# A change to a kernel

A Trainium2 kernel in raw Bass. Each change is traced through the code before it is run; then its result is given, and at the end why.

## The inputs

From the reference program:

~~~python
D_MODEL = 1024
BATCH = 1
SEQ = 256
DEPTH = 2
DEC_BATCH = 8
DEC_SEQ = 4
PAST_LEN = 2048
PAGE_SIZE = 128
N_MIXERS = 2
N_MLSTM_LAYERS = (DEPTH + 1) // 2
N_CMLP_LAYERS = DEPTH // 2
MLSTM_PROJ = 2
MLSTM_INNER = MLSTM_PROJ * D_MODEL
MLSTM_HEADS = 4
MLSTM_HEAD_DIM = MLSTM_INNER // MLSTM_HEADS
QKV_BLOCK = 4
N_QKV_BLOCKS = MLSTM_INNER // QKV_BLOCK
CONV_WIDTH = 4
MLSTM_CHUNK = 64
STAB_INIT = -1e30
CMLP_CHUNK = 128
CMLP_HIDDEN = 4 * D_MODEL
CMLP_HALF = CMLP_HIDDEN // 2
CMLP_GROUPS = 8
CMLP_GROUP_DIM = CMLP_HALF // CMLP_GROUPS
MOE_GROUPS = 4
MOE_EXPERTS_PER_GROUP = 8
MOE_TOP_GROUPS = 1
MOE_TOP_K = 2
MOE_HIDDEN = 512
kernel_name = 'mlstm_gmlp_hier_moe_decoder_step'
~~~

The reference program's inputs, by name, type and shape:

~~~text
x_prompt: float32 [1, 256, 1024]
x_sample: float32 [8, 4, 1024]
state_mlstm_C: float32 [1, 8, 4, 512, 512]
state_mlstm_n: float32 [1, 8, 4, 512]
state_mlstm_m: float32 [1, 8, 4]
state_mlstm_conv: float32 [1, 8, 3, 2048]
norm_mix: float32 [2, 1024]
norm_ffn: float32 [2, 1024]
norm_final: float32 [1024]
mlstm_w_up: float32 [1, 1024, 4096]
mlstm_conv_w: float32 [1, 4, 2048]
mlstm_conv_b: float32 [1, 2048]
mlstm_w_q: float32 [1, 512, 4, 4]
mlstm_w_k: float32 [1, 512, 4, 4]
mlstm_w_v: float32 [1, 512, 4, 4]
mlstm_w_ig: float32 [1, 6144, 4]
mlstm_b_ig: float32 [1, 4]
mlstm_w_fg: float32 [1, 6144, 4]
mlstm_b_fg: float32 [1, 4]
mlstm_skip: float32 [1, 2048]
mlstm_hn_w: float32 [1, 4, 512]
mlstm_w_down: float32 [1, 2048, 1024]
cmlp_w_in: float32 [1, 1024, 4096]
cmlp_b_in: float32 [1, 4096]
cmlp_ln_w: float32 [1, 2048]
cmlp_ln_b: float32 [1, 2048]
cmlp_w_s: float32 [1, 8, 128, 128]
cmlp_b_s: float32 [1, 8, 128]
cmlp_w_out: float32 [1, 2048, 1024]
cmlp_b_out: float32 [1, 1024]
moe_w_rg: float32 [2, 1024, 4]
moe_b_rg: float32 [2, 4]
moe_w_re: float32 [2, 4, 1024, 8]
moe_b_re: float32 [2, 4, 8]
moe_w_gate: float32 [2, 4, 8, 1024, 512]
moe_w_up: float32 [2, 4, 8, 1024, 512]
moe_w_down: float32 [2, 4, 8, 512, 1024]
~~~

## The kernel

This version passes the check below. Parts that the changes do not touch are left out, as marked.

~~~python
from contextlib import ExitStack
import concourse.bass as bass
from concourse import mybir
F32 = mybir.dt.float32
BF16 = mybir.dt.bfloat16
I32 = mybir.dt.int32
ALU = mybir.AluOpType
ACT = mybir.ActivationFunctionType
AX = mybir.AxisListType
P = 128
D = 1024
KD = D // P
NPROMPT = 256
NB = 8
SB = 4
NS = NB * SB
NT = NPROMPT + NS
TOK = [(0, 128), (128, 128), (256, NS)]
INNER = 2048
KI = INNER // P
H = 4
DH = INNER // H
MH = DH // P
XE = 3 + NPROMPT + NB * 7
XS = 3 + NPROMPT
KSCALE = DH ** -0.5
G = 4
EPG = 8
NE = G * EPG
# ... lines 30 to 34 left out
QUADS = NE // 4
# ... lines 36 to 46 left out
PAGE = 4096
# ... lines 48 to 53 stand in the diff
KEYS = ((5, 6, 4), (3, 0, 3))
# ... lines 55 to 61 stand in the diff
    with ExitStack() as ctx:
# ... lines 63 to 65 left out
        def s(name):
            if name not in sems:
                sems[name] = ctx.enter_context(nc.semaphore("s_" + name))
            return sems[name]
        def at(t, off, *dims):
            n = 1
            for d in dims:
                n *= d
            v = t[:, off:off + n]
            if len(dims) == 1:
                return v
            if len(dims) == 2:
                return v.rearrange("p (a b) -> p a b", b=dims[1])
            return v.rearrange("p (a b c) -> p a b c", b=dims[1], c=dims[2])
        B = [ctx.enter_context(nc.psum_tensor(f"bank{i}", [P, 512], F32)) for i in range(8)]
        xT = sb("xT", [P, KD, NT])
        hT = sb("hT", [P, KD, NT])
        ident = sb("ident", [P, P])
# ... lines 84 to 86 left out
        gpk = sb("gpk", [P, 2, KD])
# ... lines 88 to 90 left out
        rbias = sb("rbias", [P, 2, 36])
# ... lines 92 to 100 left out
        xss, xstd, xrstd = small[:, 20:23], small[:, 23:26], small[:, 26:29]
# ... lines 102 to 108 left out
        after = ring0 + RING * PAGE
# ... lines 110 to 120 left out
        m0 = arena[0:4, 15296:15296 + NB]
        gb = arena[0:4, 15304:15306]
# ... lines 123 to 129 left out
        qtok = at(arena, after + 2048, DH)
        qs = at(arena, after + 4096, MH, P)
        hhp = [at(arena, after + h * 1024, 2, DH) for h in range(H)]
        hhs = [at(arena, 9648 + h * MH * NT, DH) for h in range(H)]
        zs = at(arena, 4608, KI, NT)
        xtok = at(arena, 9648, 3, D)
# ... lines 136 to 139 left out
        raw_vec = at(arena, after + 1536, 2, P)
        raw_conv = at(arena, after + 1792, INNER)
        high = ring[:, 3:6, :].rearrange("p a b -> p (a b)")
        bd = at(high, 0, 3, KI, P)
        z1 = at(arena, after + 4608, 2, DH)
        snum = at(high, 1024, DH)
        wk8 = at(high, 0, 512).bitcast(BF16).rearrange("p (a d) -> p a d", a=2)
        v8 = at(high, 512, 512).bitcast(BF16).rearrange("p (a d) -> p a d", a=2)
# ... lines 148 to 154 stand in the diff
        gt = at(high, 6144, 10, NT)
        stw = at(high, 9216, 416)
        ew = at(high, 9632, 416)
        ctmp = at(high, 9216, 2, 315)
        cv27 = at(high, 9216, KI, 27)
        qz = at(high, 10048, MH, NT)
        fw = at(arena, after + 5632, 48, 8)
        fwt = at(arena, after + 6016, 48, 8)
        row_of_block = at(arena, after + 6400, 4, P)
        wqkv = at(high, 10048 + 576, 4, 48)
        kscaled = at(high, 10816, 4, KI)
        kq = at(high, 10880, MH, 4, KI)
        acol = at(high, 11136, MH, KI)
        nraw = at(high, 11200, 512)
        cst = at(high, 11200, 2, DH)
# ... lines 170 to 260 left out
        def _(sp):
            def load(key, j, src, dst=None):
                slot, _ = place[key, j]
                sp.dma_start(page(key, j) if dst is None else dst, src).then_inc(s(f"page_landed{slot}"), 16)
# ... lines 265 to 272 left out
            def load_state(q):
                sp.dma_start(cview(q), state(A["state_mlstm_C"], q)).then_inc(s(f"c_landed{q % 6}"), 16)
            for j, (t0, n) in enumerate(TOK):
                src = A["x_prompt"][0, t0:t0 + n, :] if j < 2 else A["x_sample"].rearrange("b s n -> (b s) n")
                sp.dma_start(xtok[0:n, j, :], src).then_inc(s("x_landed" if j else "x_landed0"), 16)
            def load_rows(name, n):
                c0 = V[name]
                half, r0 = (0, c0) if c0 < 128 else (1, c0 - 128)
                a = A[name]
                flat = a if len(a.shape) == 1 else a.rearrange({2: "a b -> (a b)", 3: "a b c -> (a b c)"}[len(a.shape)])
                return sp.dma_start(raw_vec[r0:r0 + n, half, :], flat.rearrange("(r p) -> r p", p=P))
# ... lines 284 to 288 left out
            def get(dst, src):
                sp.dma_start(dst, src, allow_slow_non_contiguous=True).then_inc(s("raw_landed"), 16)
            for n, name in enumerate(("mlstm_w_q", "mlstm_w_k", "mlstm_w_v")):
                get(raw_qkv[16 * n:16 * n + 16], A[name][0].rearrange("(m n) c d -> m (n c d)", m=KI))
            for n, name in enumerate(("mlstm_w_ig", "mlstm_w_fg")):
                get(raw_if[0:48, n, :], A[name][0].rearrange("(t p) h -> t (p h)", p=P))
            get(raw_re[0:64], A["moe_w_re"].rearrange("i g (k p) e -> (i g k) (p e)", p=P))
# ... lines 296 to 312 stand in the diff
                sp.wait_ge(s("xm_mm"), 4 * (q // 2 + 2))
                load_state(q)
            for q in range(NB * H + 1):
# ... lines 316 to 318 left out
                if q > 0:
# ... lines 320 to 323 left out
                    elif r % 2 == 1:
                        load_z((r - 27) // 2)
            sp.wait_ge(s("nums_mm"), H)
            sp.wait_ge(s("cv_stored"), 128)
# ... lines 328 to 334 left out
            def experts(L, base):
# ... lines 336 to 342 left out
                def load_page(n, turn, expert, first=False):
                    slot, dst = expert_page(n)
# ... lines 345 to 358 left out
                    src = (gate, gate, up, up, down, down)[n % 6]
# ... lines 360 to 371 left out
            for j in range(8):
# ... lines 373 to 378 left out
                if j == 3:
                    sp.wait_ge(s("moe_add"), last * (2 * KD) + 2 * KD)
                    sp.dma_start(raw_ws, A["cmlp_w_s"][0].rearrange("g t s -> t g s")).then_inc(s("ws_landed"), 16)
# ... lines 382 to 384 left out
            for j in range(4):
                sp.wait_ge(s("in_mm"), 4 * (j + 3))
                load("out", j, w_out[:, :, 256 * j:256 * j + 256], k16(page("out", j)))
                if j == 1:
                    sp.wait_ge(s("vtok_mm"), 12)
                    for n, name in enumerate(("cmlp_ln_w", "cmlp_ln_b")):
                        sp.dma_start(lnwb[:, n, :], A[name].to_broadcast([P, INNER])).then_inc(s("ln_landed"), 16)
            last = experts(1, last + 1)
            sp.wait_ge(s("gu_mm"), last * 4 + 3)
            sp.dma_start(gfinal, A["norm_final"].rearrange("(o d) -> o d", o=1).to_broadcast([P, D])) \
                .then_inc(s("gpk_landed"), 16)
# ... lines 396 to 403 left out
        def _(pool):
# ... lines 405 to 414 left out
            keep(ident[:], [[-1, P]], 0, 1, 1.0, ALU.not_equal).then_inc(s("consts"), 1)
# ... lines 416 to 429 left out
            for n in range(3):
                for i in range(4):
# ... lines 432 to 434 left out
                    pool.tensor_tensor(
                        component if n < 2 else block, w.unsqueeze(2).to_broadcast([P, KI, 32]),
                        bmask[:].unsqueeze(1).to_broadcast([P, KI, 32]), ALU.mult).then_inc(s("bd"), 1)
            pool.wait_ge(s("raw_out"), 8)
            for i in range(4):
                pool.tensor_tensor(
                    bda[:].rearrange("p m (n d) -> p m n d", d=4)[:, :, :, i],
                    acol[:, i, :].unsqueeze(2).to_broadcast([P, KI, 32]),
                    bmask[:].unsqueeze(1).to_broadcast([P, KI, 32]), ALU.mult).then_inc(s("bd"), 1)
            pool.wait_ge(s("xc"), 2 * KI)
            pool.tensor_copy(cv27[:, :, 0:3], xe[:, :, NPROMPT:NPROMPT + 3]).then_inc(s("cv27"), 1)
            pool.tensor_copy(cv27[:, :, 3:27].rearrange("p m (b c) -> p m b c", c=3), sample_view_all(xe, 4)) \
                .then_inc(s("cv27"), 1)
            pool.wait_ge(s("gate_part"), KI)
# ... lines 449 to 454 left out
            pool.wait_ge(s("cv_out"), 1)
            for k in range(4):
                c0, r0 = DH * k, 32 * k
                pool.dma_start(O["conv_p"][0, 0][:, c0:c0 + DH], cvout[r0:r0 + 3]).then_inc(s("cv_stored"), 16)
                pool.dma_start(O["conv_s"][0].rearrange("b c n -> (b c) n")[:, c0:c0 + DH], cvout[r0 + 3:r0 + 27])                     .then_inc(s("cv_stored"), 16)
            pool.wait_ge(s("gates_dve"), 5)
            pool.dma_start(O["m_p"][0].rearrange("o h -> h o"), rows[32:36, NPROMPT - 1:NPROMPT],
                           allow_slow_non_contiguous=True).then_inc(s("m_stored"), 16)
            pool.dma_start(O["m_s"][0].rearrange("b h -> h b"), rows[32:36, NPROMPT + 3:NT:SB],
                           allow_slow_non_contiguous=True).then_inc(s("m_stored"), 16)
# ... lines 465 to 482 left out
            pool.iota(iota32, [[1, NE]], base=0, channel_multiplier=0,
# ... lines 484 to 494 left out
        def _(act):
            def norm(n):
                act.wait_ge(s("ss"), n // 2)
                act.activation(stdv, B[7][:, 0:NT], ACT.Sqrt, bias=eps6, scale=1.0 / D).then_inc(s("std"), 1)
            act.wait_ge(s("consts"), 7)
            act.activation(small[0:1, 60:61], small[0:1, 61:62], ACT.Sqrt)
            for j, (_, n) in enumerate(TOK):
                act.wait_ge(s("x_landed" if j else "x_landed0"), 32 if j else 16)
# ... lines 503 to 508 stand in the diff
                act.activation(xc[:, c, NPROMPT:NT].rearrange("p (b s) -> p b s", s=SB),
                               sample_view(ctmp[:, c % 2, :])[:, :, 0:4], ACT.Silu).then_inc(s("xc"), 1)
# ... lines 511 to 517 stand in the diff
                act.activation(xe[:, m, 3:XS], B[m % 4][:, 0:NPROMPT], ACT.Copy).then_inc(s("xm_out"), 1)
                act.activation(sample_view(xe[:, m, :])[:, :, 3:7],
                               B[m % 4][:, NPROMPT:NT].rearrange("p (b s) -> p b s", s=SB),
                               ACT.Copy).then_inc(s("xm_out"), 1)
                act.activation(xms[:, m, :], B[m % 4][:, NPROMPT:NT], ACT.Copy).then_inc(s("xm_out"), 1)
                if m > 0:
                    silu(m - 1)
            for m in range(4):
                query_out(m)
            silu(KI - 1)
            act.activation(small[0:1, 60:61], small[0:1, 61:62], ACT.Exp)
# ... lines 529 to 534 stand in the diff
            act.activation(gt[0:4, 4, :], gt[0:4, 3, :], ACT.Exp, scale=-1.0).then_inc(s("gates_act"), 1)
# ... lines 536 to 538 left out
            def value_out(h, i):
                j = ORDER[i]
                n = TOK[j][1]
                act.wait_ge(s("v_mm"), 3 * h + i + 1)
                act.activation(values_of(h, j)[0:n], B[VALUES[h > 0][i]][0:n, :], ACT.Copy).then_inc(s("vtok"), 1)
            for m in range(9, 12):
                query_out(m)
# ... lines 546 to 551 stand in the diff
            def by_token(j, n):
# ... lines 553 to 569 left out
            def key_out(h, i):
# ... lines 571 to 573 left out
                act.activation(wks[h % 2][0:n, j, :], B[KEYS[h > 0][i]][0:n, :], ACT.Copy, scale=tm[0:n, j, 8 + h:9 + h]) \
                    .then_inc(s("wk"), 1)
            def spread_out(h, n):
# ... lines 577 to 579 left out
                act.activation((wk8, v8)[n % 2][:, n // 2, :], B[SPREAD[h > 0][n]][:, :], ACT.Copy).then_inc(s("spread_out"), 1)
# ... lines 581 to 586 stand in the diff
                act.wait_ge(s("cp_out"), n + 1)
                act.dma_start(O["C_p"][0, 0, h].rearrange("(p i) v -> i p v", i=MH)[i], cst[:, i % 2, :]) \
                    .then_inc(s(f"cp_stored{i % 2}"), 16)
            def prompt_normaliser_out(h):
# ... lines 591 to 593 left out
                act.activation(nst[:].rearrange("o (p i) -> o p i", i=MH), B[3][0:1, :].rearrange("o (i p) -> o p i", i=MH), ACT.Copy).then_inc(s("np_out"), 1)
                act.wait_ge(s("np_out"), h + 1)
                act.dma_start(O["n_p"][0, :, h, :], nst[:]).then_inc(s("np_stored"), 16)
            def sample_hidden(h):
# ... lines 598 to 614 stand in the diff
            act.activation(decn[:], B[2][0:NB, 384:384 + H], ACT.Exp).then_inc(s("tm"), 1)
# ... lines 616 to 622 stand in the diff
                spread_out(h, 2)
                spread_out(h, 3)
# ... lines 625 to 628 left out
                if more:
                    key_out(h + 1, 2)
                    for i in range(3):
                        value_out(h + 1, i)
                prompt_state_out(h, 1)
                act.wait_ge(s("rden"), h + 1)
                for j in range(2):
                    act.wait_ge(s("num_mm"), 3 * h + 2 + j)
                    act.activation(hhp[h][:, j, :], B[(7, 0)[j]][:, :], ACT.Copy, scale=rden[:, j:j + 1]) \
                        .then_inc(s("hh"), 1)
                if more:
# ... lines 640 to 647 stand in the diff
                    weights(h + 1)
# ... lines 649 to 666 left out
            def moe(L, base):
                for m in range(KD):
# ... lines 669 to 671 left out
                    act.activation(hT[:, m, :], xT[:, m, :], ACT.Square).then_inc(s("sq"), 1)
# ... lines 673 to 691 left out
                def outputs_out(quad):
                    act.wait_ge(s("y_mm"), quad * 2 + 2)
                    for c in range(2):
                        act.activation(ysb[:, c, :], B[4 + c][:, :], ACT.Copy).then_inc(s("y_out"), 1)
# ... lines 696 to 713 left out
            for k in range(KD):
                act.activation(sqx[:, k, :], xT[:, k, :], ACT.Square).then_inc(s("sq"), 1)
            norm(2)
            table_of(ACT.Gelu_apprx_tanh)
            for m in range(2 * KI):
                act.wait_ge(s("in_scaled"), m + 1)
                dst = vT[:, m, :] if m < KI else uT[:, m - KI, :]
# ... lines 721 to 729 left out
            for n, (j, c) in enumerate(((0, 0), (1, 0), (0, 1), (1, 1), (2, 0), (2, 1))):
                m = TOK[j][1]
                act.wait_ge(s("x_tr"), KD + n // 2 + 1)
                act.activation(squares[0:m, n, :] if n < 4 else squares2[0:m, n - 4, :], B[FINAL[j][c]][0:m, :], ACT.Square,
                               accum_out=fss[0:m, 2 * j + c:2 * j + c + 1]).then_inc(s("sq"), 1)
                if n == 3:
                    act.wait_ge(s("rs"), 3)
                    act.activation(fstd[:, 0:2], ftot[:, 0:2], ACT.Sqrt, bias=eps6, scale=1.0 / D).then_inc(s("std"), 1)
            act.wait_ge(s("rs"), 4)
            act.activation(fstd[0:NS, 2:3], ftot[0:NS, 2:3], ACT.Sqrt, bias=eps6[0:NS], scale=1.0 / D) \
                .then_inc(s("std"), 1)
        @block.tensor
        def _(pe):
            mm, tr = pe.matmul, pe.transpose
# ... lines 744 to 749 left out
            def keep_busy(bank, n):
                for _ in range(n):
                    mm(B[bank][:, :], onesb[:], onesb[:, 0:1].to_broadcast([P, 512]), start=True, stop=True)
            pe.wait_ge(s("consts"), 1)
            keep_busy(7, 14)
            pe.wait_ge(s("consts"), 2)
# ... lines 756 to 777 stand in the diff
                for i in range(4):
                    ins = tr(B[7][:, 48 * i:48 * i + 48], raw_qkv[0:48].rearrange("m (p d) -> m p d", d=4)[:, :, i],
                             ident[0:48, 0:48])
                ins.then_inc(s("raw_tr"), 1)
                for n in range(8):
                    ins = tr(B[4][:, 48 * n:48 * n + 48],
                             raw_if[0:48, n // 4, :].rearrange("t (p h) -> t p h", h=4)[:, :, n % 4], ident[0:48, 0:48])
                for i in range(MH):
                    ins = tr(B[4][:, 384 + 32 * i:416 + 32 * i], nraw[0:32, i:DH:MH], ident[0:32, 0:32])
                ins.then_inc(s("raw_tr"), 1)
                for e in range(8):
                    ins = tr(B[5][:, 64 * e:64 * e + 64], raw_re[0:64].rearrange("m (p e) -> m p e", e=8)[:, :, e],
                             ident[0:64, 0:64])
                ins.then_inc(s("raw_tr"), 1)
                for g in range(4):
                    ins = tr(B[6][:, 16 * g:16 * g + 16], raw_rg[0:16].rearrange("m (p g) -> m p g", g=4)[:, :, g],
                             ident[0:16, 0:16])
                for m in range(KI):
                    ins = tr(B[6][:, 64 + 24 * m:88 + 24 * m], raw_conv[0:24, 128 * m:128 * m + 128], ident[0:24, 0:24])
                ins.then_inc(s("raw_tr"), 1)
# ... lines 798 to 814 left out
                        m += 1
# ... lines 816 to 821 stand in the diff
                    pe.wait_ge(s("h_norm"), KD * (n // 2) + k + 1)
                return ready
            def router_behind(L):
                def tile(k):
# ... lines 826 to 828 left out
                    mm(B[7][0:36, 0:NT], wr[:, L, k, :], xT[:, k, :], start=(k == 0), stop=(k == KD - 1),
# ... lines 830 to 840 left out
            def folded_gates():
# ... lines 842 to 847 left out
                ins.then_inc(s("raw_tr"), 1)
            def gate_part(m):
                if m == 0:
                    pe.wait_ge(s("raw_out"), 8)
                pe.wait_ge(s("xm_out"), 3 * m + 3)
                pe.wait_ge(s("xc"), 2 * m + 2)
                mm(B[6][0:8, 0:NT], fw[:, m, :], xc[:, m, :], start=(m == 0), stop=(m == KI - 1), skip_group_check=True)
                mm(B[6][32:40, 0:NPROMPT], fw[:, 32 + m, :], xe[:, m, 3:XS], start=(m == 0), stop=(m == KI - 1),
                   skip_group_check=True)
# ... lines 857 to 868 stand in the diff
                if m < 3:
# ... lines 870 to 881 left out
            def values_by_token(h, i):
                j = ORDER[i]
                t0, t = TOK[j]
                for c in range(MH):
                    m = MH * h + c
                    lhs = xe[:, m, 3 + t0:3 + t0 + t] if j < 2 else xms[:, m, :]
# ... lines 888 to 903 left out
            def keys_by_token(h, i):
                j = ORDER[i]
                t0, t = TOK[j]
# ... lines 907 to 944 left out
            def between(h, b):
                more = h + 1 < H
                if b == 0:
# ... lines 948 to 954 stand in the diff
                    else:
                        pe.wait_ge(s("e_ready"), 3)
# ... lines 957 to 964 stand in the diff
                    keys_by_token(h + 1, 0)
                    pe.wait_ge(s("spread_out"), 4 * h + 4)
                    keys_by_token(h + 1, 1)
                elif b == 2:
# ... lines 969 to 973 left out
                elif b == 3 and more:
# ... lines 975 to 978 left out
                elif b == 4:
                    if more:
                        pe.wait_ge(s("wk"), 3 * h + 5)
                        values_by_token(h + 1, 2)
                        pe.wait_ge(s("vtok"), 3 * h + 3)
                    else:
                        pe.wait_ge(s("spread_out"), 4 * h + 4)
                    prompt_state(h, 1)
                elif b == 5:
                    if more:
                        pe.wait_ge(s("vtok"), 3 * h + 5)
# ... lines 990 to 1002 left out
                elif b == 7:
                    pe.wait_ge(s("hh"), 3 * h + 2)
                    if more:
                        weights(h + 1)
                        pe.wait_ge(s("spread_out"), 4 * h + 5)
                        prompt_normaliser(h)
                        pe.wait_ge(s("spread_out"), 4 * h + 6)
# ... lines 1010 to 1025 left out
            gate_part(KI - 3)
            for m in range(4):
                query(m)
            gate_part(KI - 2)
            for m in range(4, 7):
                query(m)
            gate_part(KI - 1)
# ... lines 1033 to 1036 left out
            pe.wait_ge(s("masks"), 1)
            mm(B[5][0:4, 0:NT], gfold[0:96, 4:8], gt[0:96, 0, :], start=True, stop=True).then_inc(s("gates_pe"), 1)
# ... lines 1039 to 1044 stand in the diff
            pe.wait_ge(s("gates_dve"), 3)
# ... lines 1046 to 1049 left out
            pe.wait_ge(s("qs"), 1)
            for i in range(MH):
                ins = tr(B[7][:, 128 * i:128 * i + 128], qtok[:, 128 * i:128 * i + 128], ident[:])
            ins.then_inc(s("sq_mm"), 1)
            pe.wait_ge(s("head0_dve"), 1)
# ... lines 1055 to 1060 stand in the diff
            weights(0)
            query(15)
            pe.wait_ge(s("vtok"), 1)
# ... lines 1064 to 1066 left out
            for j, (t0, n) in enumerate(TOK):
                tr(B[2][0:n, 128 * j:128 * j + 128], rows[:, t0:t0 + n], ident[:])
            tr(B[2][0:NB, 384:384 + H], catA[0:4, NT:NT + 8], ident[0:4, 0:4]).then_inc(s("gates_pe"), 1)
            wait_query(pe, 15)
            values_by_token(0, 2)
# ... lines 1072 to 1085 stand in the diff
                if h > 0:
# ... lines 1087 to 1089 left out
                for b in range(NB):
# ... lines 1091 to 1095 left out
                    if b % 4 == 0:
                        pe.wait_ge(s("spread_out"), 4 * h + 2 + b // 2)
# ... lines 1098 to 1106 left out
            def hidden(m):
# ... lines 1108 to 1111 left out
                for j, (t0, n) in enumerate(TOK):
                    src = hhp[h][:, j, 128 * i:128 * i + 128] if j < 2 else hhs[h][0:NS, 128 * i:128 * i + 128]
# ... lines 1114 to 1129 left out
            def moe(L, base):
# ... lines 1131 to 1134 left out
                for n in range(6):
                    c, j = divmod(n, 3)
                    t0, t = TOK[j]
# ... lines 1138 to 1267 left out
            def v_by_token(m):
                c = (m - 5) // 4
                if m == 5:
                    pe.wait_ge(s("std"), 2)
# ... lines 1272 to 1293 left out
            def final_rows(m, j):
                t0, t = TOK[j]
                return tr(B[FINAL[j][m // 4]][0:t, 128 * (m % 4):128 * (m % 4) + 128], xT[:, m, t0:t0 + t], ident[:])
            for m in range(KD):
# ... lines 1298 to 1300 left out
                if m % 4 == 3:
                    ins.then_inc(s("x_tr"), 1)
            for m in range(KD):
                ins = final_rows(m, 2)
            ins.then_inc(s("x_tr"), 1)
        @block.vector
        def _(dve):
            chain = [0]
            def link(ins):
                chain[0] += 1
                ins.then_inc(s("dve_chain"), 1)
# ... lines 1312 to 1318 stand in the diff
            dve.wait_ge(s("consts"), 2)
# ... lines 1320 to 1338 stand in the diff
            raw_copies(3, [(wif[:].rearrange("p t n -> p n t"), B[4][:, 0:384].rearrange("p (n t) -> p n t", n=8)),
                           (nT[:], B[4][:, 384:512].rearrange("p (i r) -> p i r", i=MH))])
            raw_copies(4, [(wr[:, i, :, G + EPG * g:G + EPG * g + EPG],
                            B[5][:, :].rearrange("p (e r k) -> p r k e", e=8, r=8)[:, 4 * i + g, :, :])
                           for i in range(2) for g in range(G)])
            dve.wait_ge(s("consts"), 6)
            raw_copies(5, [(wr[:, i, :, 0:G], B[6][:, 0:64].rearrange("p (g i k) -> p i k g", g=4, i=2)[:, i, :, :])
# ... lines 1346 to 1349 left out
            tt(wrk, wrk, vecs[:, V["norm_ffn"]:V["norm_ffn"] + 2 * KD].unsqueeze(2).to_broadcast([P, 2 * KD, 36]),
               ALU.mult).then_inc(s("raw_out"), 1)
            dve.wait_ge(s("consts"), 7)
# ... lines 1353 to 1359 stand in the diff
                for i in range(1, 4):
# ... lines 1361 to 1368 left out
            def places_of_pieces():
                link(dve.memset(spread[0:96], 0.0))
                for half in range(2):
                    token = ident[0:NS, 16 * half:16 * half + 16].rearrange("p (b s) -> p b s", b=4).unsqueeze(2)
                    for a in range(2):
                        to = spread[:, half, a, :].rearrange("p (b c s) -> p b c s", b=4, c=8)
                        for piece, places in enumerate(PIECES[a]):
                            c = to[32 * piece:32 * piece + 32, :, places, :]
                            copy(c, token.to_broadcast([NS, 4, c.shape[2], SB]))
                dve.tensor_reduce(fold, ident[:].rearrange("p (i s) -> p s i", i=4), AX.X, ALU.add).then_inc(s("masks"), 1)
            gi, gf, tmp, lf, ones4, fs, a, ap = (gt[0:4, n, :] for n in (1, 2, 3, 4, 5, 6, 7, 8))
            radd = gt[0:4, 9, :]
            def scan_constants():
                link(dve.memset(ones4, 1.0))
                link(dve.memset(radd, 0.0))
                link(dve.memset(gt[0:4, 5, NPROMPT:NT:SB], 0.0))
# ... lines 1385 to 1396 stand in the diff
                    dve.wait_ge(s("xc"), 2 * m - 2)
# ... lines 1398 to 1403 left out
                ins.then_inc(s("conv"), 1)
# ... lines 1405 to 1417 stand in the diff
            ts(gf, B[5][0:4, 0:NT], gb[:, 1:2], None, ALU.add).then_inc(s("gates_dve"), 1)
            bs = "p (b s) -> p b s"
            def split(h, a):
# ... lines 1421 to 1423 left out
                if h > 0:
                    dve.wait_ge(s(("wk", "vtok")[a]), 3 * h)
                else:
                    dve.wait_ge(s("head0_dve"), 2 - a)
                link(copy(pieces[0:32, a, :], x))
                link(tt(z1[32:64, a, :], x, pieces[0:32, a, :], ALU.subtract))
                link(copy(pieces[32:64, a, :], z1[32:64, a, :]))
                tt(pieces[64:96, a, :], z1[32:64, a, :], pieces[32:64, a, :], ALU.subtract).then_inc(s("pieces"), 1)
            dve.wait_ge(s("v_mm"), 1)
            copy(vts[0], B[VALUES[0][0]][0:NS, :]).then_inc(s("head0_dve"), 1)
# ... lines 1434 to 1439 left out
            link(tt(gt[0:4, 8, NPROMPT:NT:SB], gt[0:4, 8, NPROMPT:NT:SB], m0[:], ALU.max))
# ... lines 1441 to 1459 left out
            def queries(h):
                dve.wait_ge(s("bc_exp"), 2 * h + 2)
                dve.wait_ge(s("qs"), 2)
# ... lines 1463 to 1480 left out
            def denominators(h):
# ... lines 1482 to 1491 left out
                dve.reciprocal(rden[:, 0:2], dden[:, 0:2])
                dve.reciprocal(rden[0:NS, 2:3], dden[0:NS, 2:3]).then_inc(s("rden"), 1)
# ... lines 1494 to 1502 left out
            def head_statistics(h, j):
# ... lines 1504 to 1507 left out
                link(dve.bn_aggr(headmv[0:n, c, :], lnst[0:n]))
# ... lines 1509 to 1516 stand in the diff
                    for i in range(MH):
# ... lines 1518 to 1525 left out
                    elif b in (2, 3, 4) and h > 0:
                        head_statistics(h - 1, b - 2)
                    elif b == 5:
                        denominators(h)
                    elif b == 7:
# ... lines 1531 to 1536 left out
            link(dve.reciprocal(mean, mvsd))
# ... lines 1538 to 1555 left out
            for m in range(KD):
                dve.wait_ge(s("down_mm"), m + 1)
                tt(xT[:, m, :], xT[:, m, :], B[m % 4][:, 0:NT], ALU.add).then_inc(s("down_add"), 1)
            def moe(L, base):
# ... lines 1560 to 1582 left out
                copy(lgT[0:36, :], B[7][0:36, 0:NT]).then_inc(s("lgT"), 1)
# ... lines 1584 to 1590 left out
                dve.reciprocal(rs[0:NS, 2:3], B[6][0:NS, 194:195]).then_inc(s("rs"), 1)
# ... lines 1592 to 1654 left out
                def features(q, j):
                    dve.wait_ge(s("ht_tr"), q * 2 + (j + 1))
                    copy(hxT[:, j, :], B[2][:, 256 * j:256 * j + 256]).then_inc(s("ht"), 1)
# ... lines 1658 to 1677 left out
                def add_outputs(q):
                    for m in range(KD):
                        dve.wait_ge(s("scatter_mm"), q * KD + (m + 1))
                        tt(xT[:, m, :], xT[:, m, :], B[SCATTER[m % 3]][:, 0:NT], ALU.add).then_inc(s("moe_add"), 1)
                def quad(q, buf, first=False):
                    step = q * 9
                    product(q, 0)
                    if first:
                        for n in range(4):
                            dve.wait_ge(s("tokrow_mm"), 4 * L + n + 1)
                            copy(tokrow[:, n, :], B[TOKROW[n]][:, 0:NT]).then_inc(s("tokrow"), 1)
# ... lines 1689 to 1694 left out
                    row_weights(buf, step)
# ... lines 1696 to 1702 stand in the diff
                dve.wait_ge(s("table"), L + 1)
# ... lines 1704 to 1712 left out
            copy(rep[0:4, :].rearrange("p (b s) -> p b s", s=SB), ident[0:4, 0:4].unsqueeze(1).to_broadcast([4, NB, SB])) \
                .then_inc(s("masks"), 1)
            dve.wait_ge(s("std"), 2)
            link(dve.reciprocal(rstd, stdv))
# ... lines 1717 to 1721 left out
            def spatial_weights():
                for n in range(2):
                    dve.wait_ge(s("ws_tr"), n + 1)
                    copy(wsT[:, 4 * n:4 * n + 4, :], B[4 + n][:, :].rearrange("p (g t) -> p g t", g=4)) \
                        .then_inc(s("ws_out"), 1)
            def values(c):
                for j in range(3):
# ... lines 1729 to 1731 left out
                    copy(vtk[0:t, j, 512 * c:512 * c + 512], B[4 + n % 4][0:t, :]).then_inc(s("vtk"), 1)
# ... lines 1733 to 1751 left out
            def mixed(m):
# ... lines 1753 to 1755 left out
                link(tt(mixt[:, 0:256].rearrange("p (j t) -> p j t", j=2), B[4 + m % 4][:, 0:256].rearrange("p (j t) -> p j t", j=2),
                        bsb[:, g, :].unsqueeze(1).to_broadcast([P, 2, P]), ALU.add))
                link(tt(mixt[:, 256:NT].rearrange(bs, s=SB), B[4 + m % 4][:, 256:NT].rearrange(bs, s=SB),
                        bsb[:, g, 0:SB].unsqueeze(1).to_broadcast([P, NB, SB]), ALU.add))
# ... lines 1760 to 1776 left out
            for m in range(KD):
                dve.wait_ge(s("out_mm"), m + 1)
# ... lines 1779 to 1785 stand in the diff
            link(dve.reciprocal(rs[:, 0:2], fstd[:, 0:2]))
            for n in range(6):
                j, c = divmod(n, 2)
                t = TOK[j][1]
                if n == 4:
                    dve.wait_ge(s("std"), 4)
                    link(dve.reciprocal(rs[0:NS, 2:3], fstd[0:NS, 2:3]))
# ... lines 1793 to 1799 left out
_INS = ["x_prompt", "x_sample", "state_mlstm_C", "state_mlstm_n", "state_mlstm_m", "state_mlstm_conv",
        "norm_mix", "norm_ffn", "norm_final", "mlstm_w_up", "mlstm_conv_w", "mlstm_conv_b", "mlstm_w_q", "mlstm_w_k",
        "mlstm_w_v", "mlstm_w_ig", "mlstm_b_ig", "mlstm_w_fg", "mlstm_b_fg", "mlstm_skip", "mlstm_hn_w",
        "mlstm_w_down", "cmlp_w_in", "cmlp_b_in", "cmlp_ln_w", "cmlp_ln_b", "cmlp_w_s", "cmlp_b_s", "cmlp_w_out",
        "cmlp_b_out", "moe_w_rg", "moe_b_rg", "moe_w_re", "moe_b_re", "moe_w_gate", "moe_w_up", "moe_w_down"]
_OUTS = [("y_p", (1, NPROMPT, D)), ("y_s", (NB, SB, D)), ("C_p", (1, 1, H, DH, DH)), ("n_p", (1, 1, H, DH)),
         ("m_p", (1, 1, H)), ("conv_p", (1, 1, 3, INNER)), ("C_s", (1, NB, H, DH, DH)), ("n_s", (1, NB, H, DH)),
# ... lines 1807 to 1813 left out
    arrays, ins, outs = {}, {}, {}
# ... lines 1815 to 1817 left out
        ins[name] = nc.dram_tensor(f"in_{name}", a.shape, _mybir.dt.from_np(a.dtype), kind="ExternalInput").ap()
# ... lines 1819 to 1823 left out
~~~

## The check

Each version is built for the chip and then run in the instruction-level simulator with its race detector on. The run must end, and the outputs must be finite and agree with the reference within bounds. A version can fail by a data race, a semaphore race, a deadlock, NaN or inf, wrong values, a read of memory that it has not written, or a refusal by the build. The simulator fills memory that was never written with NaN and refuses most reads of bytes that still belong to an earlier tile. The race detector takes semaphore waits and drains, with what follows from them, as order. Queue order serves between TensorE's matmuls and transposes, except in the row-tile case below; on another engine it does not order a compute instruction's write after an earlier compute instruction's read, whatever the distance. It also counts as data races, when nothing orders them, two engines on one PSUM bank and 32-partition quadrant, reads included; two matmuls from different row tiles of one tiling mode into one bank and quadrant; and two Pool instructions in which different Q7 cores both read or both write the same 16 partitions, the cores being counted from each operand's start partition. A wait on an engine's compute instruction covers its earlier compute instructions. Most reads of SBUF or PSUM bytes last written under another tensor's name are refused, padding included.

## Change 1, to the kernel above

~~~diff
--- before.py
+++ after.py
@@ -48,6 +48,9 @@
 RING = 6
 NEG = -1.0e30
 ZLAG = 3
+LATE = 8
+GATE_PARTS = {5: (0,), 6: (1,), 7: (2,), 8: (3, 4), 9: (5, 6), **{m: (m - 3,) for m in range(10, KI)}}
+FIRST = (0, 1, 4, 5)
 UPD = (5, 6, 1, 2)
 PIECES = ((slice(0, 3), slice(3, 6), slice(6, 8)), (slice(0, 8, 3), slice(1, 8, 3), slice(2, 8, 3)))
 ORDER = (2, 0, 1)
@@ -55,7 +58,7 @@
 VALUES = ((6, 4, 3), (0, 7, 3))
 Q_DVE = (4, 5, 6, 7, 8)
 Q_ACT = tuple(m for m in range(KI) if m not in Q_DVE)
-SPREAD = ((3, 1, 3, 0), (3, 7, 3, 0))
+SPREAD = ((5, 1, 3, 0), (3, 7, 3, 0))
 STATE = (7, 0, 7, 3)
 EARLIER = 1024.0
 def build(nc, A, O):
@@ -148,7 +151,7 @@
         pieces = at(arena, 16640, 512).bitcast(BF16).rearrange("p (a d) -> p a d", a=2)
         spread = at(arena, 16384, 256).bitcast(BF16).rearrange("p (h a m) -> p h a m", h=2, a=2)
         fold = at(arena, 17152, NS)
-        cvout = at(high, 1024, DH)
+        cvout = at(high, 11200, DH)
         vtoks = [at(arena, after + 5632, 2, DH), at(high, 6144, 3, DH)]
         wks = [at(arena, after + 6656, 3, DH), at(high, 7680, 3, DH)]
         vts = [arena[0:NS, 15872:15872 + DH], vtoks[1][0:NS, 2, :]]
@@ -296,17 +299,19 @@
             get(raw_rg[0:16], A["moe_w_rg"].rearrange("i (k p) g -> (i k) (p g)", p=P))
             get(raw_conv[0:24], A["state_mlstm_conv"][0].rearrange("b c n -> (b c) n"))
             get(nraw[0:32], A["state_mlstm_n"][0].rearrange("b h d -> (b h) d"))
-            get(m0[:], A["state_mlstm_m"][0].rearrange("b h -> h b"))
-            get(gb[:, 0:1], A["mlstm_b_ig"].rearrange("o h -> h o"))
-            get(gb[:, 1:2], A["mlstm_b_fg"].rearrange("o h -> h o"))
-            for i in range(2):
-                get(rbias[:, i, 0:G], A["moe_b_rg"][i:i + 1].to_broadcast([P, G]))
-                get(rbias[:, i, G:36], A["moe_b_re"][i:i + 1].rearrange("o g e -> o (g e)").to_broadcast([P, NE]))
             def load_z(j):
                 load("z", j, w_up[:, :, 2048 + 512 * j:2560 + 512 * j], k8(page("z", j)))
             for j in range(1, 3):
                 load("up", j, w_up[:, :, 512 * j:512 * j + 512], k8(page("up", j)))
-            sp.dma_start(gpk[:], A["norm_ffn"].rearrange("i (p k) -> p i k", k=KD)).then_inc(s("gpk_landed"), 16)
+            def get_late(dst, src):
+                sp.dma_start(dst, src, allow_slow_non_contiguous=True).then_inc(s("gpk_landed"), 16)
+            get_late(m0[:], A["state_mlstm_m"][0].rearrange("b h -> h b"))
+            get_late(gb[:, 0:1], A["mlstm_b_ig"].rearrange("o h -> h o"))
+            get_late(gb[:, 1:2], A["mlstm_b_fg"].rearrange("o h -> h o"))
+            for i in range(2):
+                get_late(rbias[:, i, 0:G], A["moe_b_rg"][i:i + 1].to_broadcast([P, G]))
+                get_late(rbias[:, i, G:36], A["moe_b_re"][i:i + 1].rearrange("o g e -> o (g e)").to_broadcast([P, NE]))
+            get_late(gpk[:], A["norm_ffn"].rearrange("i (p k) -> p i k", k=KD))
             sp.wait_ge(s("xm_mm"), 4)
             load("up", 3, w_up[:, :, 1536:2048], k8(page("up", 3)))
             for q in range(6):
@@ -503,6 +508,9 @@
                 act.activation(xsq[0:n, j, :], xtok[0:n, j, :], ACT.Square, accum_out=xss[0:n, j:j + 1]).then_inc(s("xss"), 1)
             act.wait_ge(s("xss"), 3)
             act.activation(xstd, xss, ACT.Sqrt, bias=eps6, scale=1.0 / D).then_inc(s("std"), 1)
+            for k in range(4, KD):
+                act.wait_ge(s("x_tr"), k + 1)
+                act.activation(xT[:, k, :], B[FIRST[k % 4]][:, 0:NT], ACT.Copy).then_inc(s("xss"), 1)
             def silu(c):
                 act.wait_ge(s("conv"), c + 1)
                 act.activation(xc[:, c, 0:NPROMPT], ctmp[:, c % 2, 0:NPROMPT], ACT.Silu).then_inc(s("xc"), 1)
@@ -511,7 +519,7 @@
             def query_out(m):
                 act.wait_ge(s("q_mm"), m + 1)
                 if m == 0:
-                    act.wait_ge(s("raw_tr"), 5)
+                    act.wait_ge(s("raw_tr"), 6)
                 act.activation(qT[:, m, :], bank_of_query(m)[:, 0:NT], ACT.Copy).then_inc(s("q_act"), 1)
             for m in range(KI):
                 act.wait_ge(s("xm_mm"), m + 1)
@@ -529,6 +537,7 @@
             act.wait_ge(s("gate_part"), KI)
             act.wait_ge(s("consts"), 9)
             act.activation(gt[0:8, 0, :], B[6][0:8, 0:NT], ACT.Copy).then_inc(s("gates_act"), 1)
+            act.wait_ge(s("gpk_landed"), 16 * LATE)
             act.wait_ge(s("gates_pe"), 1)
             act.activation(gt[0:4, 3, :], B[5][0:4, 0:NT], ACT.Abs, bias=gb[:, 1:2]).then_inc(s("gates_act"), 1)
             act.wait_ge(s("gates_act"), 2)
@@ -546,6 +555,8 @@
             act.wait_ge(s("sq_mm"), 1)
             act.activation(qtok, B[7][:, :], ACT.Copy).then_inc(s("qs"), 1)
             act.activation(small[0:1, 60:61], small[0:1, 61:62], ACT.Exp)
+            act.wait_ge(s("cv_tr"), 1)
+            act.activation(cvout, B[2][:, :], ACT.Copy).then_inc(s("cv_out"), 1)
             query_out(12)
             query_out(13)
             value_out(0, 1)
@@ -581,6 +592,8 @@
             def prompt_state_out(h, i):
                 n = MH * h + i
                 act.wait_ge(s("cp_mm"), n + 1)
+                if n == 0:
+                    act.wait_ge(s("cv_stored"), 128)
                 if n >= 2:
                     act.wait_ge(s(f"cp_stored{i % 2}"), 16 * (n // 2))
                 act.activation(cst[:, i % 2, :], B[state_bank(h, i)][:, :], ACT.Copy).then_inc(s("cp_out"), 1)
@@ -598,17 +611,16 @@
                 act.wait_ge(s("nums_mm"), h + 1)
                 act.activation(hhs[h][0:NS], B[7][0:NS, :], ACT.Copy, scale=rden[0:NS, 2:3]).then_inc(s("hh"), 1)
             decays(0)
+            query_out(14)
             act.wait_ge(s("sq_mm"), 2)
             act.activation(qs.rearrange("p i t -> p (i t)"), B[7][:, :], ACT.Copy).then_inc(s("qs"), 1)
+            query_out(15)
             act.wait_ge(s("gates_pe"), 4)
             for j in range(2):
                 act.activation(tm[:, j, 8:12], by_token(j, 3), ACT.Exp).then_inc(s("tm"), 1)
             act.wait_ge(s("tm"), 3)
             key_out(0, 1)
             key_out(0, 2)
-            query_out(14)
-            query_out(15)
-            value_out(0, 2)
             for j, (_, n) in enumerate(TOK):
                 act.activation(tm[0:n, j, 0:4], by_token(j, 0), ACT.Copy).then_inc(s("tm"), 1)
                 act.activation(tm[0:n, j, 4:8], by_token(j, 1), ACT.Exp, scale=-1.0).then_inc(s("tm"), 1)
@@ -616,7 +628,7 @@
             act.wait_ge(s("tm"), 10)
             spread_out(0, 1)
             spread_out(0, 0)
-            act.wait_ge(s("cv_tr"), 1)
+            value_out(0, 2)
             weights(0)
             for h in range(H):
                 more = h + 1 < H
@@ -640,8 +652,6 @@
                     spread_out(h + 1, 0)
                     spread_out(h + 1, 1)
                 act.wait_ge(s("c_mm"), 32 * h + 29)
-                if h == 0:
-                    act.wait_ge(s("cv_stored"), 128)
                 act.activation(snum, B[4][:, :], ACT.Copy).then_inc(s("snum"), 1)
                 if more:
                     decays(h + 1)
@@ -756,22 +766,22 @@
             pe.wait_ge(s("x_landed0"), 16)
             pe.wait_ge(s("x_landed"), 32)
             for k in range(KD):
-                if k >= 2:
-                    pe.wait_ge(s("xT"), k - 1)
+                if k >= 4:
+                    pe.wait_ge(s("xT"), k - 3)
                 for j, (t0, n) in enumerate(TOK):
-                    ins = tr(B[k % 2][:, t0:t0 + n], xtok[0:n, j, 128 * k:128 * k + 128], ident[0:n, 0:n])
+                    ins = tr(B[FIRST[k % 4]][:, t0:t0 + n], xtok[0:n, j, 128 * k:128 * k + 128], ident[0:n, 0:n])
                 ins.then_inc(s("x_tr"), 1)
                 if k == 2:
                     pe.wait_ge(s("gmix_landed"), 16)
-                    tr(B[2][:, 0:16], raw_vec[0:16, 0, :], ident[0:16, 0:16])
-                if k == 6:
+                    tr(B[2][:, 0:16], raw_vec[0:16, 0, :], ident[0:16, 0:16]).then_inc(s("raw_tr"), 1)
+                if k == 4:
                     pe.wait_ge(s("xrstd"), 1)
                     for j, (t0, n) in enumerate(TOK):
                         ins = mm(B[3][:, t0:t0 + n], xrstd[0:n, j:j + 1].to_broadcast([n, P]), ident[0:n, 0:n],
                                  start=True, stop=True)
                     ins.then_inc(s("raw_tr"), 1)
             def small_weights():
-                pe.wait_ge(s("raw_landed"), 16 * (3 + 2 + 4 + 3 + 4))
+                pe.wait_ge(s("raw_landed"), 16 * (3 + 2 + 4))
                 pe.wait_ge(s("vec_landed"), 16 * (len(vec_rows) - 1))
                 tr(B[7][:, 192:320], raw_vec[:, 0, :], ident[:])
                 tr(B[7][:, 320:384], raw_vec[0:64, 1, :], ident[0:64, 0:64])
@@ -816,6 +826,7 @@
             def normed(n):
                 def ready(k):
                     if k == 0:
+                        pe.wait_ge(s("xss"), 4)
                         pe.wait_ge(s("half_landed"), 16)
                     elif k == 4:
                         landed(pe, "up", 0)
@@ -857,12 +868,13 @@
                 mm(B[6][64:72, NPROMPT:NT], fw[:, 32 + m, :], xms[:, m, :], start=(m == 0), stop=(m == KI - 1),
                    skip_group_check=True).then_inc(s("gate_part"), 1)
             def behind_up(m):
-                if m == 0:
+                if m == 1:
                     small_weights()
-                elif m == 2:
+                elif m == 3:
                     folded_gates()
-                elif m > 2:
-                    gate_part(m - 3)
+                elif m > 4:
+                    for n in GATE_PARTS[m]:
+                        gate_part(n)
             dense("up", 4, 4, 512, KD, lambda k: hT[:, k, :], "xm_mm", lambda m: pe.wait_ge(s("xm_out"), 3 * m + 3),
                   first=normed(0), after=behind_up)
             def query(m):
@@ -948,7 +960,7 @@
                     if h > 0:
                         pe.wait_ge(s("cp_out"), MH * h)
                     else:
-                        pe.wait_ge(s("spread_out"), 1)
+                        pe.wait_ge(s("vtok"), 2)
                     spread_row(h, 2)
                     if h > 0:
                         pe.wait_ge(s("ns_out"), h)
@@ -957,8 +969,6 @@
                     spread_row(h, 3)
                     if h > 0:
                         pe.wait_ge(s("hh"), 3 * h)
-                    else:
-                        pe.wait_ge(s("cv_out"), 1)
                     scores(h)
                 elif b == 1 and more:
                     pe.wait_ge(s("spread_out"), 4 * h + 3)
@@ -1039,6 +1049,12 @@
             mm(B[4][0:4, 0:NT], gfold[0:96, 0:4], gt[0:96, 0, :], start=True, stop=True).then_inc(s("gates_pe"), 1)
             values_by_token(0, 0)
             sample_queries()
+            pe.wait_ge(s("cv27"), 2)
+            for c in range(4):
+                for strip in range(4):
+                    ins = mm(B[2][32 * strip:32 * strip + 27, 128 * c:128 * c + 128], cv27[:, 4 * strip + c, :], ident[:],
+                             start=True, stop=True)
+            ins.then_inc(s("cv_tr"), 1)
             for m in range(9, 12):
                 query(m)
             pe.wait_ge(s("gates_act"), 2)
@@ -1055,6 +1071,7 @@
             keys_by_token(0, 1)
             query(14)
             pe.wait_ge(s("gates_dve"), 4)
+            pe.wait_ge(s("cv_out"), 1)
             mm(B[2][0:NS, 352:356], rows[96:100, NPROMPT:NT], ident[96:100, 96:100], start=True, stop=True) \
                 .then_inc(s("gates_pe"), 1)
             wait_query(pe, 9)
@@ -1072,14 +1089,6 @@
             pe.wait_ge(s("masks"), 2)
             wait_query(pe, 14)
             spread_row(0, 1)
-            pe.wait_ge(s("cv27"), 2)
-            pe.wait_ge(s("qs"), 2)
-            for c in range(4):
-                for strip in range(4):
-                    ins = mm(B[7][32 * strip:32 * strip + 27, 128 * c:128 * c + 128], cv27[:, 4 * strip + c, :], ident[:],
-                             start=True, stop=True)
-            ins.then_inc(s("cv_tr"), 1)
-            pe.wait_ge(s("vtok"), 2)
             spread_row(0, 0)
             for h in range(H):
                 pe.wait_ge(s("qz"), 2 * h + 1)
@@ -1312,7 +1321,7 @@
                 dve.wait_ge(s("dve_chain"), chain[0])
             tt, ts, stt, copy = dve.tensor_tensor, dve.tensor_scalar, dve.scalar_tensor_tensor, dve.tensor_copy
             def raw_copies(n, copies):
-                dve.wait_ge(s("raw_tr"), n)
+                dve.wait_ge(s("raw_tr"), n if n == 1 else n + 1)
                 for dst, src in copies:
                     ins = copy(dst, src)
                 ins.then_inc(s("raw_out"), 1)
@@ -1320,19 +1329,21 @@
             for i in range(4):
                 copy(row_of_block[:, i, :].rearrange("p (n d) -> p n d", d=4),
                      ident[:, i:P:4].unsqueeze(2).to_broadcast([P, 32, 4]))
-            for k in range(KD):
+            for k in range(4):
                 dve.wait_ge(s("x_tr"), k + 1)
-                copy(xT[:, k, :], B[k % 2][:, 0:NT]).then_inc(s("xT"), 1)
-                if k == 3:
-                    dve.wait_ge(s("std"), 1)
-                    dve.reciprocal(xrstd, xstd).then_inc(s("xrstd"), 1)
+                copy(xT[:, k, :], B[FIRST[k]][:, 0:NT]).then_inc(s("xT"), 1)
+            dve.wait_ge(s("std"), 1)
+            dve.reciprocal(xrstd, xstd).then_inc(s("xrstd"), 1)
             raw_copies(1, [(vecs[:, 0:16], B[2][:, 0:16])])
             dve.wait_ge(s("raw_out"), 1)
-            dve.wait_ge(s("xT"), KD)
+            dve.wait_ge(s("raw_tr"), 2)
+            dve.wait_ge(s("xT"), 4)
             for k in range(KD):
+                if k >= 4:
+                    dve.wait_ge(s("xss"), k)
                 stt(hT[:, k, :], xT[:, k, :], vecs[:, NORM[0] + k:NORM[0] + k + 1], B[3][:, 0:NT], ALU.mult, ALU.mult) \
                     .then_inc(s("h_norm"), 1)
-            dve.wait_ge(s("raw_tr"), 2)
+            dve.wait_ge(s("raw_tr"), 3)
             raw_qkv_tr = B[7][:, 0:192].rearrange("p (i m) -> p i m", i=4)
             ts(kscaled, raw_qkv_tr[:, :, 16:32], KSCALE, None, ALU.mult)
             raw_copies(2, [(vecs[:, 16:192], B[7][:, 208:384]), (wqkv, raw_qkv_tr)])
@@ -1353,7 +1364,7 @@
             dve.tensor_reduce(gfold, ident[:, 0:96].rearrange("p (g c) -> p c g", g=3)[:, 0:8, :], AX.X, ALU.add) \
                 .then_inc(s("masks"), 1)
             def fold_gates():
-                dve.wait_ge(s("raw_tr"), 6)
+                dve.wait_ge(s("raw_tr"), 7)
                 r = [B[4 + i][:, 0:384].rearrange("p (t n) -> p t n", n=8) for i in range(4)]
                 w = [wqkv[:, i, :].unsqueeze(2).to_broadcast([P, 48, 8]) for i in range(4)]
                 link(tt(fw, r[0], w[0], ALU.mult))
@@ -1385,12 +1396,12 @@
                 link(dve.memset(gt[0:4, 9, NPROMPT:NT:SB], -1.0e38))
             W = XE - 3
             for m in range(KI):
-                if m == 2:
+                if m == 3:
                     fold_gates()
                     fold_keys()
-                elif m == 5:
+                elif m == 6:
                     places_of_pieces()
-                elif m == 6:
+                elif m == 7:
                     scan_constants()
                 dve.wait_ge(s("xm_out"), 3 * m + 3)
                 if m >= 2:
@@ -1405,13 +1416,15 @@
             def query_out(m):
                 dve.wait_ge(s("q_mm"), m + 1)
                 copy(qT[:, m, :], bank_of_query(m)[:, 0:NT]).then_inc(s("q_dve"), 1)
-            for m in range(4, 8):
+            for m in range(4, 7):
                 query_out(m)
             dve.wait_ge(s("gate_part"), KI)
             dve.wait_ge(s("consts"), 9)
             copy(gt[64:72, 0, NPROMPT:NT], B[6][64:72, NPROMPT:NT])
             copy(gt[32:40, 0, 0:NPROMPT], B[6][32:40, 0:NPROMPT]).then_inc(s("gates_dve"), 1)
-            query_out(8)
+            for m in range(7, 9):
+                query_out(m)
+            dve.wait_ge(s("gpk_landed"), 16 * LATE)
             dve.wait_ge(s("gates_pe"), 2)
             ts(gi, B[4][0:4, 0:NT], gb[:, 0:1], None, ALU.add).then_inc(s("gates_dve"), 1)
             dve.wait_ge(s("gates_act"), 2)
@@ -1509,8 +1522,6 @@
                 copy(mvsd[0:n, c:c + 1], headmv[0:n, c, 1:2]).then_inc(s("mv"), 1)
             dve.wait_ge(s("consts"), 10)
             queries(0)
-            dve.wait_ge(s("cv_tr"), 1)
-            copy(cvout, B[7][:, :]).then_inc(s("cv_out"), 1)
             dve.wait_ge(s("tm"), 10)
             for h in range(H):
                 for b in range(NB):
@@ -1696,7 +1707,6 @@
                     gathered(q + 1, 1 - buf)
                     product(q, 1)
                     features(q, 1)
-                dve.wait_ge(s("gpk_landed"), 16)
                 gathered(base * 2, 0)
                 quad(base * 2, 0, first=True)
                 quad(base * 2 + 1, 1)
@@ -1779,7 +1789,7 @@
                 stt(xT[:, m, :], B[m % 4][:, 0:NT], vec("cmlp_b_out", m), xT[:, m, :], ALU.add, ALU.add) \
                     .then_inc(s("out_add"), 1)
             moe(1, last + 1)
-            dve.wait_ge(s("gpk_landed"), 32)
+            dve.wait_ge(s("gpk_landed"), 16 * (LATE + 1))
             dve.wait_ge(s("sq"), 3 * KD + 4)
             tt(ftot[:, 0:2], fss[:, 0:4:2], fss[:, 1:4:2], ALU.add).then_inc(s("rs"), 1)
             dve.wait_ge(s("std"), 3)
~~~

### Trace

1. Hunks in order.
- Constants: LATE=8, GATE_PARTS, FIRST=(0,1,4,5); SPREAD[0][0] moves from bank 3 to bank 5.
- `cvout` moves from high 1024 to high 11200.
- SP: eight small loads move from `raw_landed` to `gpk_landed`.
- ACT: copies xT 4..7 and increments `xss`; `raw_tr` 5 becomes 6; waits for `gpk_landed`; takes over the cvout copy, now from B[2]; query_out 14/15 and value_out(0,2) are reordered; the `cv_stored` wait moves.
- PE: x transposes use four banks; `raw_tr` gains one increment; small_weights, folded_gates and gate_part run later; the conv-state matmuls move from B[7] to B[2] and earlier; several waits change.
- DVE: xT 0..3 only, renumbered `raw_tr` waits, later folds, reordered query copies, no cvout copy, new `gpk_landed` counts.

2. Do the small-load counts agree? `raw_landed` now gets 3 (q,k,v) + 2 (ig,fg) + re + rg + conv + nraw = 9 increments of 16, which equals 3+2+4. `gpk_landed` gets m0, two gb, four rbias and gpk = 8, so 128 is LATE*16. ACT waits for 128 before `bias=gb[:, 1:2]`. DVE waits for 128 before `gb[:, 0:1]`, ahead of m0 and rbias. The Trainium skill's page on DMA says that only the full count means landed; 128 is the full total of the eight. The ninth, `gfinal`, is issued after `gu_mm` of the second experts, and the final wait is 144. This closes.

3. Do the first transposes deadlock? Banks for k=0..7 are 0,1,4,5,0,1,4,5. PE at k=4 waits xT 1, at k=7 xT 4. DVE copies 0..3 as x_tr reaches 4, waits std 1, then writes xrstd. PE at k=4 transposes (x_tr 5), then waits xrstd 1. ACT raises std after its three squares, before needing x_tr 5. There is no cycle. DVE's h_norm for k=4 waits xss 4 and for k=7 waits xss 7; ACT's increments for them are the 4th and 7th. This closes.

4. Is bank 0 or 1 reused early? PE waits xss 4 before k=0 of the first up product, so B[0] has been read. The product for m=0 waits h_norm up to 8, which implies xss 7; so B[1], B[4] and B[5] are free for later products, provided the first product takes one m at a time. The body of `dense` is left out; only `m += 1` shows, and no verdict rests on it.

5. `raw_tr` sequence: vec rows at k=2 give 1, the xrstd broadcast at k=4 gives 2, qkv 3, if/nraw 4, re 5, rg/conv 6, folded gates 7. DVE waits 1, 2, 3, and raw_copies(3), (4), (5) wait 4, 5, 6; fold_gates waits 7; ACT waits 6. All agree.

6. Gate parts: m=5 gives 0, 6 gives 1, 7 gives 2, 8 gives 3 and 4, 9 gives 5 and 6, 10 gives 7, 15 gives 12, then 13, 14, 15 follow. Sixteen in order. Part 0 waits raw_out 8, which DVE reaches at its m=3 after folded_gates, itself behind up m=3. Up products 0..3 wait for no xm_out. At m=9, part 6 needs xc 14, from silu(6) after xm_mm 8. No cycle.

7. SPREAD[0][0]=5: who reads B[5] before the next write? `spread_out(0, 0)` follows `spread_out(0, 1)`, and the update at h=0, b=0 waits spread_out 4h+2 = 2, covering both. Before it, KEYS[0][0]=5 was the user, and the key pieces derive from that key data. The body of spread_row, with its wait, is left out. `spread_row(0,2)` uses B[3] and now waits vtok 2, the count after value_out(0,1) and value_out(0,2), if head 0's first value is DVE's `vts[0]` copy as printed. No fault is visible.

8. PE's removed `qs` 2 wait: does B[7] get overwritten while ACT reads it? The head loop begins with `qz` 1, and DVE's queries(0) waits `qs` 2 first. This orders it.

9. cvout at high 11200 covers 11200..11711, shared with nraw and cst. nraw's transposes are earlier on PE, and ACT's write follows `cv_tr`. cst is first written after `cv_stored` 128, that is eight stores of 16. This closes.

10. The moved copy: what does `act.activation(cvout, B[2][:, :], ACT.Copy)` read? All 128 partitions and all 512 columns. The producers are `mm(B[2][32 * strip:32 * strip + 27, 128 * c:128 * c + 128], cv27[...], ident[:])`. For strip 0 these write partitions 0..26; strip 1, 32..58; strip 2, 64..90; strip 3, 96..122. Partitions 27..31, 59..63, 91..95 and 123..127 are not written by them. The Trainium skill's page on PSUM says that data on the inactive partitions of a written quadrant stay untouched.

11. Does something earlier fill those gaps? Under the old code the bank was B[7], which `keep_busy(7, 14)` writes 512 wide on all partitions, as do the four `tr(B[7][:, 128 * i:128 * i + 128], qtok...)`. For B[2] the printed earlier writers are `tr(B[2][:, 0:16], ...)` and the up products on banks m%4, NT=288 columns wide. Small and folded weights go to B[4] to B[7]; values_by_token(0,0) goes to B[6]; a query is read as 0:NT in any bank. So columns 288..511 of B[2] on partitions 27..31 and the other three gaps have no printed writer before the copy. The later B[2] writers (352:356, the token transposes, 384:388) come after `cv_out` 1. The stores take only rows r0..r0+26, so the gap would not reach an output, but the copy itself reads it. A left-out keep_busy on bank 2 could fill it; none is printed.

12. Other B[2] accesses: the gates product at 352:356 waits `cv_out` 1, so it follows the read. Whether queries 7 to 13 use B[2] depends on bank_of_query, which is left out. That is a possible race, not a shown one.

13. Weighing: counts, cycles and buffer moves close. The copy of the whole of B[2] meets never-written PSUM on every schedule, since its gaps depend on no timing. It is met before any output. The forecast is a refused read of unwritten memory, with a NaN report as the near alternative and a hidden B[2] race behind it.

Verdict before the run: it reads memory that it has not written, or goes out of bounds (chance of passing: 17 in 100).

### Result

The version read memory that it had not written, or went out of bounds.

~~~text
RuntimeError: Attempt to read data for psum tensor bank2 (id: 3) accessed memory that's partially uninitialized
~~~

## Trying a fix

Steps 10 and 11 found it: "bank2" is `B[2]`, and "partially uninitialized" fits the five-partition gaps after each 27-row strip, read by the moved `cvout` copy. The repair must read only written rows; `cvout`'s stores need no others.

~~~diff
--- before.py
+++ after.py
@@ -557,5 +557,7 @@
             act.activation(small[0:1, 60:61], small[0:1, 61:62], ACT.Exp)
             act.wait_ge(s("cv_tr"), 1)
-            act.activation(cvout, B[2][:, :], ACT.Copy).then_inc(s("cv_out"), 1)
+            for r0 in range(0, P, 32):
+                ins = act.activation(cvout[r0:r0 + 27], B[2][r0:r0 + 27, :], ACT.Copy)
+            ins.then_inc(s("cv_out"), 1)
             query_out(12)
             query_out(13)
~~~

Each of the four copies reads 27 partitions that the matmuls wrote across all 512 columns, and the Pool stores take exactly those rows. The single increment sits on the last copy, so a wait for `cv_out` 1 covers all four and every count stays. The new starts 0, 32, 64 and 96 are ordinary. The remaining risk is a second fault behind the first, such as a query still held in `B[2]` or a race around `SPREAD` bank 5. Chance of passing: 77 in 100.

The patched version passed the check.

The pass confirms that the whole-bank read in the `cvout` copy was the fault. The patch cures it: the four copies read 4 * 27 = 108 partitions, all of them written. It adds no wait and gives up no part of the change, at the cost of three more instructions on ACT. No other printed place needs the same mend. The possible races in bank 2 and around bank 5 did not show; the patched version was not run on a chip.

## Why change 1 failed

The rule comes from the message and the check: the simulator refuses most reads of PSUM bytes that were never written, such as this copy's. Before the change, the copy read `B[7]`, which `keep_busy(7, 14)` and the four 128-column `qtok` transposes had filled completely.

On a chip the gap would be stale PSUM, which the Trainium skill's page on PSUM says persists. The stores take only `r0` to `r0+26`, and each partition is copied separately, so no output changes.

The trace in hindsight. The forecast was right, and by the right cause. Steps 10 and 11 decided it.

One detail of step 1 is wrong: seven small loads move from `raw_landed` to `gpk_landed`, where it says eight, since the `gpk` load was already counted on `gpk_landed`. Step 2's totals of nine and eight are right, and the forecast does not rest on the slip.

Steps 4, 6, 7, 11 and 12 rest partly on left-out lines: `dense`, the later increments of `raw_out`, `spread_row`, any unseen writer of bank 2, and `bank_of_query`. Step 8 does too, since the increment of `qz` is left out. The failing run settles step 11: nothing hidden filled the whole gap. The patched version keeps the semaphore counts, the bank choices and the place of the copy in ACT's order, so the doubts in steps 4, 6, 7 and 8 and the possible race in step 12 did not fail in the simulator. That says nothing about a chip.

To carry over. When a whole-bank copy is moved to another PSUM bank, add up the partitions and columns its new producers write, and check whether earlier writes, which may have covered the gaps in the old bank, cover them in the new one.
